# Transformer layer: two feed-forwards around forgetting, sparse and memory attention

A Trainium2 kernel in Tile, and a series of changes to it. Each change is traced through the code, then its result is given.

The kernel writes most phases as Python generators, called chains, and `_Flow.run` decides from modelled clocks of PE, ACT and DVE in which order their steps are emitted. Matrix products run on PE with operands split into a high and a low F32R part, ACT and DVE empty the PSUM banks, and the DMAs go out on the sync queue. After the first feed-forward, projection chains store queries, keys, values and index scores to DRAM tiles, and `selection` turns the scores into masks. The attention heads then run as chains in the pool `att`, while `fill` emits the gates and two of the three branches. Tile adds all semaphores, and each tag's `bufs` slots are first written in the order in which the steps were emitted.

## The inputs

The reference program's inputs, by name, type and shape:

~~~text
x: float32 [1, 1024, 1024]
mem: float32 [1, 256, 1024]
positions: int32 [1, 1024]
ffn1_norm: float32 [1, 1024]
ffn1_w_gate: float32 [1, 1024, 2816]
ffn1_w_up: float32 [1, 1024, 2816]
ffn1_w_down: float32 [1, 2816, 1024]
mix_norm: float32 [1, 1024]
mem_norm: float32 [1, 1024]
w_in: float32 [1, 1024, 6352]
b_forget: float32 [1, 8]
fox_q_norm: float32 [1, 64]
fox_k_norm: float32 [1, 64]
dsa_q_norm: float32 [1, 64]
dsa_k_norm: float32 [1, 64]
mem_q_norm: float32 [1, 128]
mem_k_norm: float32 [1, 128]
w_mem_kv: float32 [1, 1024, 1024]
w_branch: float32 [1, 3, 512, 1024]
w_out: float32 [1, 1024, 1024]
ffn2_norm: float32 [1, 1024]
ffn2_w_gate: float32 [1, 1024, 2816]
ffn2_w_up: float32 [1, 1024, 2816]
ffn2_w_down: float32 [1, 2816, 1024]
~~~

## The kernel

This version passes the check below. Parts that the changes do not touch are left out, as marked.

~~~python
import math
import numpy as np
import concourse.bass as bass
import concourse.tile as tile
from concourse import mybir
from concourse.masks import make_causal_mask, make_identity
F32 = mybir.dt.float32
F32R = mybir.dt.float32r
BF16 = mybir.dt.bfloat16
I32 = mybir.dt.int32
AF = mybir.ActivationFunctionType
OP = mybir.AluOpType
AX = mybir.AxisListType
PSUM = bass.MemoryType.PSUM
DRAM = bass.MemoryType.DRAM
P = 128
S = 1024
D = 1024
NT = S // P
NK = D // P
FF = 2816
NF = FF // P
MEM = 256
EPS = 1e-6
BIG = 1e30
TAKEN = -3e38
C_FQ, C_FK, C_FV, C_FF = 0, 512, 1024, 1536
C_DQ, C_DK, C_IQ, C_IK, C_MQ, C_G = 1544, 2056, 2184, 2696, 2768, 3280
class _Engine:
    def __init__(self, flow, eng, name):
        self._f, self._e, self._n = flow, eng, name
# ... lines 32 to 41 left out
    def _cost(self, op, n, a, k):
        if self._n == "PE":
            dt = a[2].dtype
            if op == "transpose":
# ... lines 46 to 56 left out
class _Chain:
    def __init__(self, gen, deps=(), start=0.0):
        self.gen, self.deps, self.t, self.done, self.gate, self.n = gen, list(deps), start, False, None, 0
class _Flow:
    LAT, SAME = 0.2, 0.13
    def __init__(self, nc):
        self.clk = {"PE": 0.0, "ACT": 0.0, "DVE": 0.0}
        self.t = self.dma = self.margin = 0.0
        self.T = _Engine(self, nc.tensor, "PE")
        self.A = _Engine(self, nc.scalar, "ACT")
        self.V = _Engine(self, nc.vector, "DVE")
        self.last = None
    def charge(self, eng, cost):
        wait = self.LAT if self.last != eng else 0.0 if eng == "PE" else self.SAME
        start = max(self.clk[eng], self.t + wait)
        self.clk[eng] = self.t = start + cost
        self.last = eng
    def sync(self):
        self.t = self.clk["PE"]
    def arrival(self):
        self.dma = max(self.dma, self.clk["PE"]) + 1.5
        return self.dma + 4.0
    def _step(self, c):
        self.t, self.last = max(c.t, *(d.t for d in c.deps)) if c.deps else c.t, None
        try:
            c.gate = None
            r = next(c.gen)
            c.n += 1
            if callable(r):
                c.gate, r = r, None
            c.t = self.t + self.margin if r is None else r
        except StopIteration:
            c.t, c.done = self.t, True
    def run(self, chains, width=3, filler=None, background=None, slack=0.0, pace=None, margin=0.0):
        self.margin = margin
        chains = list(chains)
        now = self.clk["PE"]
        for c in chains:
            c.t = max(c.t, now)
        while chains:
            chains = [c for c in chains if not c.done]
            if not chains:
                break
            if background is not None and not background.done and background.t <= self.clk["PE"]:
                self._step(background)
                continue
            ready = [c for c in chains[:width] if all(d.done for d in c.deps) and (c.gate is None or c.gate())]
            when = lambda c: max([c.t] + [d.t for d in c.deps])
            pick = next((c for c in ready if when(c) <= self.clk["PE"] + slack), None)
            if pick is None and filler is not None and not filler.done and (pace is None or pace()):
                filler.t = max(filler.t, 0.0)
                if filler.t <= self.clk["PE"] + slack:
                    pick = filler
            if pick is None:
                others = [c for c in (filler, background) if c is not None and not c.done]
                if ready:
                    pick = min(ready, key=when)
                elif others:
                    pick = min(others, key=when)
                else:
                    raise RuntimeError("chains wait for one another")
            self._step(pick)
        self.sync()
PACE, RESERVE = 4, 6
def trunk_layer_kernel(
    tc, x, mem, positions, ffn1_norm, ffn1_w_gate, ffn1_w_up, ffn1_w_down, mix_norm, mem_norm,
    w_in, b_forget, fox_q_norm, fox_k_norm, dsa_q_norm, dsa_k_norm, mem_q_norm, mem_k_norm,
    w_mem_kv, w_branch, w_out, ffn2_norm, ffn2_w_gate, ffn2_w_up, ffn2_w_down, out, dbg=None,
    phases=None,
):
    nc = tc.nc
    fl = _Flow(nc)
    T, A, V = fl.T, fl.A, fl.V
# ... lines 130 to 132 left out
    def plain(ap):
        return ap.bitcast(F32) if ap.dtype == F32R else ap
    def load(o, i):
        nc.sync.dma_start(plain(o), plain(i))
    def store(o, i):
        nc.sync.dma_start(plain(o), plain(i))
    def pool(name, bufs=1, **kw):
        return tc.alloc_tile_pool(name=name, bufs=bufs, reuse_waits="tile", **kw)
    dram = tc.alloc_tile_pool(name="dram", bufs=1, space=DRAM)
# ... lines 142 to 145 left out
    ident = const.tile([P, P], F32, name="ident")
    make_identity(nc, ident)
    identb = const.tile([P, P], BF16, name="identb")
    nc.vector.tensor_copy(identb, ident)
    trif = const.tile([P, P], F32, name="trif")
    make_causal_mask(nc, trif, -BIG)
    trib = const.tile([P, P], BF16, name="trib")
    nc.vector.tensor_copy(trib, trif)
    banks = {"pool": ps, "single": 4}
    def bank(name="bank"):
        return banks["pool"].tile([P, 512], F32, tag="a", name=name, bufs=banks["single"])
    def banks2(name="banks2"):
        return banks["pool"].tile([P, 1024], F32, tag="b", name=name, bufs=2)
    def repartition(single):
        banks["pool"].release()
        banks["pool"], banks["single"] = pool("ps", space=PSUM), single
    def split(high, low, v):
        A.copy(high, v)
        V.tensor_sub(low, v, high.bitcast(F32))
    def weights(src, shape, pool_=None, tag="w", bufs=3, factor=None):
        pool_ = pool_ or wp
        keep = fl.t, fl.last
        st = wp.tile(shape, F32, tag="wS", name="wS", bufs=2)
        for d, s in src if isinstance(src, list) else [(st, src)]:
            load(st[d] if isinstance(src, list) else d, s)
        wh = pool_.tile(shape, F32R, tag=tag + "H", name="wH", bufs=bufs)
        wl = pool_.tile(shape, F32R, tag=tag + "L", name="wL", bufs=bufs)
        if factor is not None:
            V.tensor_mul(st, st, factor)
        split(wh, wl, st)
        fl.t, fl.last = keep
        return wh, wl
    def rsqrt_mean(tp, v, n):
        shape = list(v.shape)
        V.tensor_scalar(v, v, 1.0 / n, EPS, op0=OP.mult, op1=OP.add)
        y = tp.tile(shape, F32, tag="rs_y", name="rs_y", bufs=3)
        a = tp.tile(shape, F32, tag="rs_a", name="rs_a", bufs=3)
# ... lines 183 to 192 left out
    def gain_row(tp, g):
        t = tp.tile([P, D], F32, tag="gain_row", name="gain_row", bufs=1)
        load(t, g[0].partition_broadcast(P))
        return t
    def norm_rows(tp, row, gain, uh, ul, t):
        sq = tp.tile([P, D], F32, tag="nsq", name="nsq", bufs=2)
        v = tp.tile([P, 1], F32, tag="nv", name="nv", bufs=3)
        A.activation(sq, row, AF.Square, accum_out=v)
        y = rsqrt_mean(tp, v, D)
        V.scalar_tensor_tensor(sq, row, y[:, 0:1], gain, op0=OP.mult, op1=OP.mult)
        yield
        for c in range(2):
            pt = bank("nT")
            for k in range(4):
                T.transpose(pt[:, k * P:(k + 1) * P], sq[:, (4 * c + k) * P:(4 * c + k + 1) * P], ident)
            keep = fl.t
            hs = uh[:, 4 * c:4 * c + 4, t * P:(t + 1) * P]
            ls = ul[:, 4 * c:4 * c + 4, t * P:(t + 1) * P]
            split(hs, ls, pt.rearrange("p (k t) -> p k t", k=4))
            if c == 0:
                fl.t = keep
    def mm3(pt, terms, first, last):
        n = len(terms)
        for i, (a, b) in enumerate(terms):
            T.matmul(pt, a, b, start=first and i == 0, stop=last and i == n - 1)
    class Block:
        def __init__(self, bp, srcs, ncols, bufs=5, tag="b", out=None):
            self.bp, self.srcs, self.ncols, self.bufs, self.tag, self.out = bp, srcs, ncols, bufs, tag, out
            self.ws, self.ready = [None] * len(srcs), [0.0] * len(srcs)
        def fetch(self, n=None):
            kper = 1024 // self.ncols
            for j in range(len(self.srcs) if n is None else min(n, len(self.srcs))):
                if self.ws[j] is None:
                    self.ws[j] = weights(self.srcs[j], [P, kper, self.ncols], self.bp, self.tag, self.bufs)
                    self.ready[j] = fl.arrival()
        def step(self, uh, ul, t, consume, after=None):
            self.fetch()
            if fl.clk["PE"] < self.ready[0]:
                yield self.ready[0]
            if after is not None:
                after.fetch(self.bufs - len(self.srcs))
            pt = self.out(t) if self.out else bank("tm")
            kper = 1024 // self.ncols
            for k in range(NK):
# ... lines 237 to 239 left out
                mm3(pt[:, :self.ncols], [(a, wh), (a, wl), (b, wh)], k == 0, k == NK - 1)
                if after is not None and k % kper == kper - 1:
                    after.fetch(self.bufs - len(self.srcs) + k // kper + 1)
            yield from consume(t, pt)
    def col_srcs(w, c0, ncols):
        kper = 1024 // ncols
        return [
            w[i * kper * P:(i + 1) * kper * P, c0:c0 + ncols].rearrange("(k p) f -> p k f", p=P)
            for i in range(NK // kper)
        ]
    def block_chains(blocks, uh, ul, nt, deps=None):
        cs = []
        for i, (b, consume) in enumerate(blocks):
            nxt = blocks[i + 1][0] if i + 1 < len(blocks) else None
            for t in range(getattr(consume, "first", 0), nt):
                cs.append(chain(b.step(uh, ul, t, consume, nxt if t == nt - 1 else None),
                                deps[t] if deps and i == 0 else getattr(consume, "deps", ())))
        return cs
    class FeedForward:
        def __init__(self, tp, uh, ul, h, w_gate, w_up, w_down):
            self.tp, self.uh, self.ul, self.h = tp, uh, ul, h
            self.w = (w_gate[0], w_up[0], w_down[0])
            self.got = {}
# ... lines 263 to 277 left out
        def act(self, pts, c, hh, hl):
            sl = slice(c * 512, (c + 1) * 512)
            s = self.tp.tile([P, 512], F32, tag="silu", name="silu", bufs=2)
            A.activation(s, pts[0][:, sl], AF.Silu)
            V.tensor_mul(s, s, pts[1][:, sl])
            split(hh[:, sl], hl[:, sl], s)
        def hid_tiles(self):
            return [self.tp.tile([P, S], F32R, tag=n, name=n, bufs=3) for n in ("hh", "hl")]
# ... lines 286 to 294 left out
        def hidden(self, f, ahead):
# ... lines 296 to 301 left out
            return hh, hl
        def down(self, t, pts, fs, hs, wide=False):
            sl = slice(t * P, (t + 1) * P)
            ws = [self.fetch(2, f) for f in fs]
# ... lines 306 to 319 left out
                def ahead(f=f):
                    if f + 1 < NF:
                        self.fetch(0, f + 1)
                    if f % 2:
                        self.fetch(2, f - 1)
                        self.fetch(2, f)
# ... lines 326 to 333 left out
        def last(self, t, then):
            self.down(t, [bank("dn"), bank("dn")], (NF - 2, NF - 1), self.hs[-2:])
            yield from then(t)
    def scratch(name, shape):
        return dram.tile(shape, F32, name=name)
# ... lines 339 to 355 left out
    mask_s = dram.tile([NT, P, S], BF16, name="mask_s")
    def head_norm(tp, pt, nh, bufs=4):
        hd = 512 // nh
        sq = tp.tile([P, 512], F32, tag="hx", name="hsq", bufs=bufs)
        A.activation(sq, pt, AF.Square)
        v = tp.tile([P, nh], F32, tag="hv", name="hv", bufs=3)
# ... lines 362 to 368 left out
    def turn(tp, xn, scale=None):
# ... lines 370 to 372 left out
        th = tp.tile([P, 4, P], F32R, tag="th", name="th", bufs=2)
        tl = tp.tile([P, 4, P], F32R, tag="tl", name="tl", bufs=2)
# ... lines 375 to 381 left out
    def store_pairs(dst, t, parts):
        for i, th in enumerate(parts):
            store(dst[i].rearrange("(a b) d t -> (b d) a t", b=2)[:, :, t * P:(t + 1) * P], th)
    def mem_keys(tp):
        def consume(t, pt):
            xn = head_norm(tp, pt, 4, 2)
            yield
            for i, v in enumerate(turn(tp, xn)):
                store(km_s[:, :, i].rearrange("h p m -> p h m")[:, :, t * P:(t + 1) * P], v)
        return consume
    def mem_values(tp):
        def consume(t, pt):
            th = tp.tile([P, 4, P], F32R, tag="th", name="th", bufs=2)
            tl = tp.tile([P, 4, P], F32R, tag="tl", name="tl", bufs=2)
# ... lines 396 to 400 left out
    def rope_tables(tmp, pi, cs, sn, ang, k, r):
        pf = tmp.tile([P, NT], F32, name="pos_f")
        inv = tmp.tile([P, 32], F32, name="inv_freq")
# ... lines 404 to 414 left out
        for dst, shift in ((sn, 0.0), (cs, 0.25)):
# ... lines 416 to 421 left out
            if shift:
                V.tensor_scalar_add(r, r, math.pi / 2)
            V.tensor_scalar(r, r, 3.1415925, -3.1415925, op0=OP.min, op1=OP.max)
            A.activation(dst, r, AF.Sin)
    def gained_tables(cs, sn, gr, cg, sg):
        for a in range(2):
            ga = gr[:, a * 32:(a + 1) * 32].unsqueeze(1).to_broadcast([P, NT, 32])
            gb = gr[:, (1 - a) * 32:(2 - a) * 32].unsqueeze(1).to_broadcast([P, NT, 32])
            V.tensor_tensor(cg[:, :, a], cs, ga, op=OP.mult)
            V.tensor_tensor(sg[:, :, a], sn, gb, op=OP.mult)
        V.tensor_scalar_mul(sg[:, :, 0], sg[:, :, 0], -1.0)
    def rotate(tp, o, xv, cv, sv0, sv1, n, op1=OP.add):
        t2 = tp.tile([P, n, 2, 32], F32, tag="hx", name="rot2", bufs=4)
# ... lines 435 to 442 left out
    def log_sigmoid(z, parts):
        a, e, s2, q = parts
        V.scalar_tensor_tensor(a, z, -1.0, z, op0=OP.mult, op1=OP.max)
        A.activation(e, a, AF.Exp, scale=-1.0)
        V.tensor_scalar_add(a, e, 2.0)
# ... lines 448 to 457 left out
    class Gates:
        def __init__(self, uh, ul):
            self.u, self.got, self.tp = (uh, ul), {}, None
        def fetch(self, d):
            if d < 24 and d not in self.got:
                c0 = C_G + d * P
                self.got[d] = weights(w_in[:, c0:c0 + P].rearrange("(k p) f -> p k f", p=P), [P, NK, P])
        def work(self):
            uh, ul = self.u
            self.fetch(0)
            self.fetch(1)
            for d in range(24):
                self.fetch(d + 2)
                wh, wl = self.got.pop(d)
                for c in range(2):
                    sl = slice(c * 512, (c + 1) * 512)
# ... lines 474 to 480 left out
                    sg = self.tp.tile([P, 512], F32, tag="sg", name="sg", bufs=2)
# ... lines 482 to 484 left out
    def select(sp, t):
        n = (t + 1) * P
        wk = sp.tile([P, S], F32, tag="work", name="wk", bufs=3)[:, :n]
        load(wk, sc_s[t][:, :n])
        fl.t += 4.0
        yield
        junk = sp.tile([P, S], BF16, tag="junk", name="junk", bufs=1)[:, :n]
        m, k, fm, nf = [sp.tile([P, 1], I32, tag=nm, name=nm, bufs=3) for nm in ("sm", "sk", "sf", "sn")]
        cnt = sp.tile([P, 1], F32, tag="scnt", name="scnt", bufs=3)
        V.memset(m, 0)
        thr = 511.0 - n
        A.activation(junk, wk, AF.Sign, accum_out=cnt)
        V.tensor_scalar(k, cnt, thr, -1.0, op0=OP.is_ge, op1=OP.mult)
        V.tensor_scalar(fm, k, 0x7FFFFFFF, None, op0=OP.bitwise_xor)
        for b in range(30, -1, -1):
            V.scalar_tensor_tensor(nf, m, 1 << b, fm, op0=OP.bitwise_or, op1=OP.bitwise_xor)
            yield
            A.activation(junk, wk, AF.Sign, bias=nf.bitcast(F32)[:, 0:1], accum_out=cnt)
            V.tensor_scalar(k, cnt, thr, float(1 << b), op0=OP.is_ge, op1=OP.mult)
            V.tensor_tensor(m, m, k, op=OP.bitwise_or)
        V.tensor_tensor(nf, m, fm, op=OP.bitwise_xor)
        V.tensor_scalar(nf, nf, -2147483648, None, op0=OP.bitwise_xor)
        lo = nf.bitcast(F32)
        y = sp.tile([P, S], BF16, tag="sy", name="sy", bufs=1)[:, :n]
        q = sp.tile([P, S], BF16, tag="sq", name="sq", bufs=1)[:, :n]
        c2 = sp.tile([P, 4], F32, tag="sc2", name="sc2", bufs=2)
        V.tensor_scalar(y, wk, lo[:, 0:1], 0.0, op0=OP.is_gt, op1=OP.add, accum_out=c2[:, 0:1])
        yield
        V.tensor_scalar(y, wk, lo[:, 0:1], 3e38, op0=OP.is_le, op1=OP.mult)
        V.tensor_tensor_reduce(out=q, in0=y, in1=wk, scale=1.0, scalar=3e38, op0=OP.add, op1=OP.min,
                               accum_out=c2[:, 1:2])
        yield
        V.tensor_scalar(c2[:, 0:1], c2[:, 0:1], 255.5, None, op0=OP.is_gt)
        V.copy_predicated(lo, c2[:, 0:1].bitcast(I32), c2[:, 1:2])
        V.tensor_scalar(y, wk, lo[:, 0:1], 0.0, op0=OP.is_gt, op1=OP.add, accum_out=c2[:, 2:3])
        V.tensor_scalar(c2[:, 3:4], c2[:, 2:3], -1.0, 256.0, op0=OP.mult, op1=OP.add)
        yield
        V.tensor_scalar(q, wk, lo[:, 0:1], None, op0=OP.is_equal)
        yield
        one = sp.tile([P, 1], F32, tag="one", name="one", bufs=1)
        V.memset(one, 1.0)
        V.tensor_tensor_scan(wk, one.to_broadcast([P, n]), q, 0.0, OP.mult, OP.add)
        yield
        V.scalar_tensor_tensor(q, wk, c2[:, 3:4], q, op0=OP.is_le, op1=OP.mult)
        V.tensor_tensor(y, y, q, op=OP.add)
        mk = sp.tile([P, S], BF16, tag="mk", name="mk", bufs=1)[:, :n]
        V.tensor_scalar(mk, y, 1.0, BIG, op0=OP.subtract, op1=OP.mult)
        store(mask_s[t][:, :n], mk)
        yield
    def store_sums(tp, sums, dst):
        V.reciprocal(sums, sums)
        yield
        rt = bank("rT")
        T.transpose(rt[0:8, 0:P], sums, ident)
        rs = tp.tile([8, P], F32, tag="rs", name="rs", bufs=2)
        V.tensor_copy(rs, rt[0:8, 0:P])
        store(dst, rs)
    def head64(tp, operands, bias, tri, dst, rdst, tags=None):
        qs, kh, kl, v, there = operands()
        sums = tp.tile([P, NT], F32, tag="sums", name="sums", bufs=3)
        fl.t = max(fl.clk["PE"], there)
        yield
        def scores(ch):
            prs = []
            for t in (2 * ch, 2 * ch + 1):
                n = (t + 1) * P
                q = qs[:, t * P:(t + 1) * P]
                tag, bufs = ("ns", 4) if tags is None or ch % 2 == 0 else (tags[t % 2], 2)
                ns = tp.tile([P, S], F32, tag=tag, name="ns", bufs=bufs)[:, :n]
                nmx = tp.tile([P, 2], F32, tag="nmx", name="nmx", bufs=4)
                parts = []
                for c0 in range(0, n, 512):
                    c1 = min(n, c0 + 512)
                    diag = tri and c1 == n
                    sp = bank("sp")[:, :c1 - c0]
                    mm3(sp, [(q, kh[:, c0:c1]), (q, kl[:, c0:c1])], True, not diag)
                    if diag:
                        T.matmul(sp[:, -P:], identb, trib, start=False, stop=True)
                    parts.append((c0, c1, sp))
                keep = fl.t
                best = 3e38
                for i, (c0, c1, sp) in enumerate(parts):
                    V.tensor_tensor_reduce(
                        out=ns[:, c0:c1], in0=sp, in1=bias(t)[:, c0:c1], scale=-0.125, scalar=best,
                        op0=OP.add, op1=OP.min, accum_out=nmx[:, i:i + 1],
                    )
                    best = nmx[:, i:i + 1]
                A.activation(ns, ns, AF.Exp, bias=best, scale=-1.0, accum_out=sums[:, t:t + 1])
                prs.append((ns, fl.t))
                if t % 2 == 0:
                    fl.t = keep
            return prs
        po, prs = None, scores(0)
        for ch in range(4):
            if tags is not None and ch < 3:
                fl.t = max(prs[0][1] - 2.5, fl.clk["PE"] - 1.0)
                yield
                ahead = scores(ch + 1)
# ... lines 583 to 587 left out
            def pv(i, w, ph, pl):
                last = i == ch
                for j, pp in enumerate((ph, pl)):
                    T.matmul(po[:, o0:o0 + 256], v[:, 2 * i], pp[:, 0:256], start=i == 0 and j == 0, stop=False)
                    q0 = P if last else 0
                    T.matmul(po[:, o0 + q0:o0 + 256], v[:, 2 * i + 1], pp[:, 256:w],
                             start=False, stop=last and j == 1)
            wait = []
            for i in range(ch + 1):
# ... lines 597 to 605 left out
                ph = tp.tile([P, 512], F32R, tag="ph", name="ph", bufs=3)
                pl = tp.tile([P, 512], F32R, tag="pl", name="pl", bufs=3)
                split(ph[:, :w], pl[:, :w], pt[:, :w])
                wait.append((fl.t, i, w, ph, pl))
                if len(wait) > 1:
                    fl.t = wait[0][0]
                    pv(*wait.pop(0)[1:])
                fl.t = max(keep, wait[0][0])
                yield
            pv(*wait.pop(0)[1:])
            if ch % 2:
                lo = tp.tile([P, 512], F32, tag="lo", name="lo", bufs=1)
                os = tp.tile([P, 512], F32, tag="os", name="os", bufs=2)
# ... lines 619 to 622 left out
            if ch < 3:
                prs = ahead if tags is not None else scores(ch + 1)
        yield from store_sums(tp, sums, rdst)
    def load_q(tp, src, h, tag="qs"):
        t = tp.tile([P, S], F32R, tag=tag, name="qs", bufs=2)
        for i in range(2):
            load(t[i * 64:(i + 1) * 64], src[i, h])
        return t
    def load_k(tp, parts):
        ks = []
        for i in range(2):
            t = tp.tile([P, S], F32R, tag=f"ks{i}", name=f"ks{i}", bufs=2)
            for b in range(2):
                load(t[b * 64:(b + 1) * 64], parts[i])
            ks.append(t)
        return ks
    def load_v(tp, src):
        t = tp.tile([P, NT, P], F32R, tag="vs", name="vs", bufs=2)
        load(t, src)
        return t
    def fox_head(tp, h):
        cb = tp.tile([P, S], F32, tag="cb", name="cb", bufs=2)
        def operands():
            r = (load_q(tp, fq_s, h), *load_k(tp, (fk_s[0, h], fk_s[1, h])), load_v(tp, fv_s[h]))
            load(cb, c_s[h].partition_broadcast(P))
            return (*r, fl.clk["PE"] + 4.0)
        yield from head64(tp, operands, lambda t: cb, True, o_s[0, h // 2][(h % 2) * 64:(h % 2 + 1) * 64], r_s[0, h])
    def sparse_head(tp, kv, masks, h, got):
        def operands():
            for i in (h, h + 1):
                if i < 8 and i not in got:
                    got[i] = load_q(tp, dq_s, i, ("qs", "qs", "cb")[i % 3]), fl.clk["PE"] + 4.0
            return (got[h][0], *kv, got[h][1])
        yield from head64(tp, operands, lambda t: masks[t], False,
                          o_s[1, h // 2][(h % 2) * 64:(h % 2 + 1) * 64], r_s[1, h],
                          (("ks0", "ks1"), ("vs", "cb"))[h % 2])
    def mem_head(tp, h):
        scale = 128.0 ** -0.5
        qh = tp.tile([P, S], F32R, tag="qs", name="qs", bufs=2)
        ql = tp.tile([P, S], F32R, tag="vs", name="vs", bufs=2)
        km = tp.tile([P, 2, MEM], F32R, tag="ks0", name="km", bufs=2)
        vm = tp.tile([P, 2, 2, P], F32R, tag="ks1", name="vm", bufs=2)
        load(qh, mq_s[0, h])
        load(ql, mq_s[1, h])
        load(km, km_s[h])
        load(vm, vm_s[h])
        sums = tp.tile([P, NT], F32, tag="sums", name="sums", bufs=3)
        fl.t = max(fl.t, fl.clk["PE"]) + 4.0
        yield
        for cp in range(2):
            po = None
            for ch in (2 * cp, 2 * cp + 1):
                prs = []
                sp = bank("spm")
                for t in (2 * ch, 2 * ch + 1):
                    sl = slice(t * P, (t + 1) * P)
                    mm3(sp[:, (t % 2) * MEM:(t % 2 + 1) * MEM],
                        [(qh[:, sl], km[:, 0]), (qh[:, sl], km[:, 1]), (ql[:, sl], km[:, 0])], True, True)
                ns = tp.tile([P, S], F32, tag="ns", name="ns", bufs=4)
                nmx = tp.tile([P, 2], F32, tag="nmx", name="nmx", bufs=4)
                V.reduce_max(nmx, sp.rearrange("p (a m) -> p a m", a=2), axis=AX.X)
                V.tensor_scalar_mul(nmx, nmx, -scale)
                for i in range(2):
                    A.activation(ns[:, i * MEM:(i + 1) * MEM], sp[:, i * MEM:(i + 1) * MEM], AF.Exp,
                                 bias=nmx[:, i:i + 1], scale=scale, accum_out=sums[:, 2 * ch + i:2 * ch + i + 1])
                yield
                pt = bank("pT")
                for kb in range(2):
                    for i in range(2):
                        T.transpose(pt[:, (2 * kb + i) * P:(2 * kb + i + 1) * P],
                                    ns[:, i * MEM + kb * P:i * MEM + (kb + 1) * P], ident)
                ph = tp.tile([P, 512], F32R, tag="ph", name="ph", bufs=3)
                pl = tp.tile([P, 512], F32R, tag="pl", name="pl", bufs=3)
                split(ph, pl, pt)
                yield
                if po is None:
                    po = bank("po")
                o0 = (ch - 2 * cp) * 256
                for kb in range(2):
                    va, vb = vm[:, 0, kb], vm[:, 1, kb]
                    ks = slice(kb * 256, (kb + 1) * 256)
                    mm3(po[:, o0:o0 + 256], [(va, ph[:, ks]), (va, pl[:, ks]), (vb, ph[:, ks])], kb == 0, kb == 1)
            os = tp.tile([P, 512], F32, tag="os", name="os", bufs=2)
            A.copy(os, po)
            store(o_s[2, h][:, cp * 512:(cp + 1) * 512], os)
        yield from store_sums(tp, sums, r_s[2, h])
    def branch(tp, n, os_, first, dst):
        got = {}
        def fetch(dp):
            if dp < 4 and dp not in got:
                got[dp] = weights(w_branch[n][:, dp * 256:(dp + 1) * 256].rearrange("(k p) f -> p k f", p=P), [P, 4, 256])
        fetch(0)
        fetch(1)
        for dp in range(4):
            fetch(dp + 2)
            wh, wl = got.pop(dp)
            for c in range(2):
                for d in (2 * dp, 2 * dp + 1):
                    ds_ = slice((d % 2) * P, (d % 2 + 1) * P)
                    sl = slice(c * 512, (c + 1) * 512)
                    g = tp.tile([P, 512], F32, tag="bg", name="bg", bufs=3)
                    load(g, g_s[n * 8 + d][:, sl])
                    if not first:
                        m = tp.tile([P, 512], F32, tag="bm", name="bm", bufs=3)
# ... lines 727 to 733 left out
                    V.scalar_tensor_tensor(g, g, 1.0, pt, op0=OP.add, op1=OP.mult)
                    if not first:
                        V.tensor_add(g, g, m)
                    if dst is None:
# ... lines 738 to 743 left out
    def o_loaded(op, n, k):
        f = op.tile([P, S], F32, tag="oR", name="oR", bufs=2)
        w = 2 if n < 2 else 1
        for b in range(w):
            load(f[b * P // w:(b + 1) * P // w],
                 r_s[n, w * k + b].rearrange("t q -> (t q)").partition_broadcast(P // w))
        return weights(o_s[n, k], [P, S], op, "o", 8, f)
    up = pool("u", side="right")
    uh = up.tile([P, NK, S], F32R, name="uh")
    ul = up.tile([P, NK, S], F32R, name="ul")
    hp = pool("h", side="right")
    h = hp.tile([P, NT, D], F32, name="h")
    nmp = pool("norm1")
    mkp = pool("memkv")
    mh = mkp.tile([P, NK, MEM], F32R, name="mh")
    ml = mkp.tile([P, NK, MEM], F32R, name="ml")
    mgain = mkp.tile([P, D], F32, name="mgain")
# ... lines 761 to 767 left out
    blocks = [(Block(mkp, col_srcs(w_mem_kv, 0, 512), 512, 4), mem_keys(mkp)),
              (Block(mkp, col_srcs(w_mem_kv, 512, 512), 512, 4), mem_values(mkp))]
    mnorm = [chain(norm_rows(nmp, rows[t], mgain, mh, ml, t)) for t in range(2)]
    def x_norm(t):
        if t >= NT - 2:
            load(h[:, t], x[t * P:(t + 1) * P, :])
        yield from norm_rows(nmp, h[:, t], gain, uh, ul, t)
    xnorm = [chain(x_norm(t), [mnorm[t - NT + 2]] if t >= NT - 2 else ()) for t in range(NT)]
    kv = block_chains(blocks, mh, ml, 2, [[c] for c in mnorm])
    order = mnorm + xnorm[:1]
    for t in range(3):
        order += kv[t:t + 1] + xnorm[t + 1:t + 2]
    fl.run(order + kv[3:] + xnorm[4:], width=3)
    mkp.release()
    nmp.release()
    tp = pool("ffn1")
    ff = FeedForward(tp, uh, ul, h, ffn1_w_gate, ffn1_w_up, ffn1_w_down)
    fl.run([chain(ff.first())])
    gfx, gfk, gmx, gmk = [vec.tile([P, 1], F32, name=n) for n in ("gfx", "gfk", "gmx", "gmk")]
    for dst, src in ((gfx, fox_q_norm), (gfk, fox_k_norm)):
        for b in range(2):
            load(dst[b * 64:(b + 1) * 64], src[0].unsqueeze(1))
# ... lines 790 to 793 left out
    bf = vec.tile([P, 8], F32, name="bf")
    load(bf, b_forget[0].partition_broadcast(P))
    g_dq, g_dk = [vec.tile([P, 64], F32, name=n) for n in ("g_dq", "g_dk")]
    load(g_dq, dsa_q_norm[0].partition_broadcast(P))
    load(g_dk, dsa_k_norm[0].partition_broadcast(P))
    pos_i = vec.tile([P, NT], I32, name="pos_i")
# ... lines 800 to 811 left out
    def narrow_out(t):
        while len(nps) < 2:
            nps.append(banks2("nar"))
        return nps[t // 4][:, (t % 4) * 256:(t % 4 + 1) * 256]
    def narrow(t, pt):
        return
        yield
    def to_mix(t):
        store(h_s[t], h[:, t])
        yield from norm_rows(tp, h[:, t], gain2, uh, ul, t)
    nb = Block(wp, narrow_srcs(), 256, 3, "w", narrow_out)
    nb.fetch()
# ... lines 824 to 826 left out
    nch = block_chains([(nb, narrow)], uh, ul, NT, [[c] for c in lastc])
    order = lastc[:3]
    for t in range(NT):
        order += [nch[t]] + lastc[t + 3:t + 4]
    fl.run(order, width=4)
    tp.release()
    hp.release()
# ... lines 834 to 838 left out
    gates.tp = sgp
    gates_f = chain(gates.work())
    cs, sn = tp.tile([P, NT, 32], F32, name="rope_cos"), tp.tile([P, NT, 32], F32, name="rope_sin")
    cgq, sgq = [tp.tile([P, NT, 2, 32], F32, name=n) for n in ("cgq", "sgq")]
    iw = tp.tile([P, NT, 8], F32, name="iw")
    ikk = [tp.tile([P, S], F32R, name=f"ikk{i}") for i in range(2)]
    mk_block = lambda c0: Block(blk, col_srcs(w_in, c0, 512), 512)
    mq_block = mk_block(C_MQ)
    mq_block.fetch()
    def prepare():
        ab = [sel.tile([P, 4, 256], F32, tag="work", name="ab", bufs=3) for _ in range(2)]
# ... lines 850 to 852 left out
        vB = tp.tile([P, NT, P], F32R, tag="iqs", name="vB", bufs=2)
        z = tmp.tile([P, NT, 8], F32, name="z")
# ... lines 855 to 860 left out
        a2 = sel.tile([P, 2, NT, 32], F32, tag="junk", name="angles", bufs=1)
        r2 = sel.tile([P, NT, 32], F32, tag="mk", name="angle_r", bufs=1)
        yield
        yield from rope_tables(tmp, pos_i, cs, sn, a2[:, 0], a2[:, 1], r2)
        yield
        gk = tp.tile([P, 2, NT, 2, 32], F32, tag="iqs", name="gained_k", bufs=2)
        gained_tables(cs, sn, g_dk, gk[:, 0], gk[:, 1])
        yield
        kk = sel.tile([P, NT, 2, 64], F32, tag="work", name="kk", bufs=3)
        csb = cs.unsqueeze(2).to_broadcast([P, NT, 2, 32])
        sq = tp.tile([P, 512], F32, tag="hx", name="hsq", bufs=4)
# ... lines 872 to 879 left out
        v = tp.tile([P, NT], F32, tag="hv", name="hv", bufs=3)
# ... lines 881 to 900 left out
        ls = sel.tile([P, 4, NT, 8], F32, tag="mk", name="ls", bufs=1)
# ... lines 902 to 906 left out
        lrow = tp.tile([8, S], F32, tag="iqs", name="lrow", bufs=2)
        crow = tp.tile([8, S], F32, tag="iqs", name="crow", bufs=2)
        one = sel.tile([P, 1], F32, tag="one", name="one", bufs=1)
# ... lines 910 to 914 left out
        tmp.release()
    prep = chain(prepare())
    sel_ready = []
    def index_queries(t, pt):
        o = tp.tile([P, 512], F32, tag="hx", name="hxn", bufs=4)
        cb = cs[:, t].unsqueeze(1).unsqueeze(1).to_broadcast([P, 8, 2, 32])
        sb = sn[:, t].unsqueeze(1).to_broadcast([P, 8, 32])
        rotate(tp, o.rearrange("p (h a d) -> p h a d", h=8, a=2), pt.rearrange("p (h a d) -> p h a d", h=8, a=2),
               cb, sb, sb, 8, OP.subtract)
        yield
        store_pairs(iq_s, t, turn(tp, o))
        yield lambda: len(sel_ready) >= t - 3
        stk = tp.tile([P, 8, P], F32R, tag="iqs", name="iqs", bufs=2)
        for i in range(2):
# ... lines 929 to 932 left out
        acc = sel.tile([P, S], F32, tag="work", name="acc", bufs=3)
        start = fl.t
        for h_ in range(8):
            fl.t = max(start, fl.clk["PE"])
            pt2 = banks2("isc")
            for c0 in range(0, n, 512):
# ... lines 939 to 944 left out
            else:
                V.scalar_tensor_tensor(acc[:, :n], pt2[:, :n], iw[:, t, h_:h_ + 1], acc[:, :n], op0=OP.mult, op1=OP.add)
            yield ready
        V.tensor_tensor(acc[:, n - P:n], acc[:, n - P:n], trib, op=OP.add)
        store(sc_s[t][:, :n], acc[:, :n])
        sel_ready.append(t)
    def selection():
        active, nxt = [], 2
        while active or nxt < NT:
            while len(active) < 2 and nxt < NT and nxt in sel_ready:
                active.append(chain(select(sel, nxt), start=fl.clk["PE"]))
                nxt += 1
            if not active:
                yield fl.clk["PE"] + 5.0
                continue
            c = min(active, key=lambda c: c.t)
            fl._step(c)
            active = [c for c in active if not c.done]
            yield min([c.t for c in active], default=fl.clk["PE"])
    index_queries.first, index_queries.deps = 2, [prep]
    sel_c = chain(selection())
    def normed(dst, nh, scale):
        def consume(t, pt):
            xn = head_norm(tp, pt, nh)
            yield
            parts = turn(tp, xn, scale)
            if nh == 8:
                store_pairs(dst, t, parts)
            else:
                for i, w in enumerate(parts):
                    store(dst[i].rearrange("h d t -> d h t")[:, :, t * P:(t + 1) * P], w)
        return consume
    def sparse_queries(t, pt):
        xn = head_norm(tp, pt, 8)
        o = tp.tile([P, 512], F32, tag="hx", name="hsq", bufs=4)
        bc = lambda a, s: a.unsqueeze(1).to_broadcast(s)
        rotate(tp, o.rearrange("p (h a d) -> p h a d", h=8, a=2), xn.rearrange("p (h a d) -> p h a d", h=8, a=2),
               bc(cgq[:, t], [P, 8, 2, 32]), bc(sgq[:, t, 0], [P, 8, 32]), bc(sgq[:, t, 1], [P, 8, 32]), 8)
        yield
        store_pairs(dq_s, t, turn(tp, o))
    def fox_values(t, pt):
        vt = tp.tile([P, 8, P], F32R, tag="iqs", name="iqs", bufs=2)
        split(vt[:, :, 0:64], vt[:, :, 64:128], pt.rearrange("p (h d) -> p h d", h=8))
        store(fv_s.rearrange("h p t d -> p h t d")[:, :, t], vt)
        return
        yield
    blocks = [(mq_block, normed(mq_s, 4, gmx[:, 0:1])), (mk_block(C_IQ), index_queries),
              (mk_block(C_FK), normed(fk_s, 8, None)), (mk_block(C_FQ), normed(fq_s, 8, gfx[:, 0:1])),
              (mk_block(C_FV), fox_values), (mk_block(C_DQ), sparse_queries)]
    chains = block_chains(blocks, uh, ul, NT)
    fl.run(chains[:2] + [prep] + chains[2:], width=5, filler=gates_f, background=sel_c, margin=0.5)
    tp.release()
    blk.release()
    while gates_f.n % 2:
        fl._step(gates_f)
    repartition(8)
    tp = pool("att")
    masks = []
    right = {"up": up}
    def finish(c):
        keep, keep_clk = (fl.t, fl.last), dict(fl.clk)
        while not c.done:
            fl._step(c)
        (fl.t, fl.last), fl.clk = keep, keep_clk
    def fill():
        yield from gates_f.gen
        finish(sel_c)
        sgp.release()
        sel.release()
        up.release()
        op = right["op"] = pool("o", side="right")
        os_ = []
        for k in range(4):
            os_.append(o_loaded(op, 2, k))
            yield fl.clk["PE"] + 2.0
        yield from branch(op, 2, os_, True, None)
        os_ = []
        for k in range(4):
            while not foxes[2 * k + 1].done:
                yield fl.clk["PE"] + 1.0
            os_.append(o_loaded(op, 0, k))
            yield fl.clk["PE"] + 2.0
        for t in branch(op, 0, os_, False, None):
            if len(b_os) < 4 and sparses[2 * len(b_os) + 1].done:
                b_os.append(o_loaded(op, 1, len(b_os)))
            yield t
    shared, b_os, q_got = [], [], {}
    def sparse_operands():
        for t in range(NT):
            masks.append(tp.tile([P, (t + 1) * P], BF16, name=f"mask{t}"))
            if t < 2:
                if t:
                    V.memset(masks[t][:, :P], 0.0)
                V.tensor_copy(masks[t][:, t * P:], trib)
            else:
                load(masks[t], mask_s[t][:, :(t + 1) * P])
        shared.extend((*load_k(tp, (dk_s[0], dk_s[1])), load_v(tp, vB_s)))
    def sparse_chain(i):
        if i == 0:
            finish(sel_c)
            sparse_operands()
        else:
            yield lambda: len(shared) > 0
        yield from sparse_head(tp, shared, masks, i, q_got)
    mems = [chain(mem_head(tp, i)) for i in range(4)]
    foxes = [chain(fox_head(tp, i)) for i in range(8)]
    sparses = [chain(sparse_chain(i)) for i in range(8)]
    fill_c = chain(fill())
    heads = mems + foxes + sparses
    left = 2 * 24 * 2 - gates_f.n + 40
    total = 4 * 10 + 8 * 16 + 8 * 20
    def pace():
        return fill_c.n <= min(left * (sum(c.n for c in heads) / total) + PACE, left - RESERVE)
    fl.run(heads, width=2, filler=fill_c, background=sel_c, pace=pace)
    op = right["op"]
    tp.release()
    up = pool("u2")
    uh = up.tile([P, NK, S], F32R, name="uh2")
    ul = up.tile([P, NK, S], F32R, name="ul2")
    tp = pool("merge")
    def last_branch():
        while len(b_os) < 4:
            b_os.append(o_loaded(op, 1, len(b_os)))
        yield fl.clk["PE"] + 8.0
        yield lambda: fill_c.done
        yield from branch(tp, 1, b_os, False, (uh, ul))
    fl.run([chain(last_branch())], filler=fill_c)
    while not fill_c.done:
        fl._step(fill_c)
    tp.release()
    op.release()
    repartition(4)
    hp = pool("h2", side="right")
    h = hp.tile([P, NT, D], F32, name="h2")
# ... lines 1079 to 1083 left out
    def residual(half):
        def consume(t, pt):
            hv = h[:, t, half * 512:(half + 1) * 512]
            V.tensor_add(hv, hv, pt)
            if half:
                yield from norm_rows(tp, h[:, t], gain3, uh, ul, t)
        return consume
    blocks = [(Block(blk, col_srcs(w_out, i * 512, 512), 512), residual(i)) for i in range(2)]
    fl.run(block_chains(blocks, uh, ul, NT), width=4)
    blk.release()
    tp.release()
    tp = pool("ffn2")
    ff = FeedForward(tp, uh, ul, h, ffn2_w_gate, ffn2_w_up, ffn2_w_down)
    fl.run([chain(ff.first())])
    ff.middle()
    def to_out(t):
        store(out[t * P:(t + 1) * P, :], h[:, t])
        return
        yield
    fl.run([chain(ff.last(t, to_out)) for t in range(NT)])
    tp.release()
    hp.release()
# ... lines 1106 to 1111 left out
_INS = ["x", "mem", "positions", "ffn1_norm", "ffn1_w_gate", "ffn1_w_up", "ffn1_w_down", "mix_norm", "mem_norm",
        "w_in", "b_forget", "fox_q_norm", "fox_k_norm", "dsa_q_norm", "dsa_k_norm", "mem_q_norm", "mem_k_norm",
        "w_mem_kv", "w_branch", "w_out", "ffn2_norm", "ffn2_w_gate", "ffn2_w_up", "ffn2_w_down"]
def kernel(**inputs):
    import concourse.bacc as bacc
    from concourse.bass_utils import run_bass_kernel_spmd
    nc = bacc.Bacc("TRN2", target_bir_lowering=False, num_devices=1)
    arrays, args = {}, []
    for name in _INS:
        a = np.ascontiguousarray(inputs[name])
        arrays["in_" + name] = a
        args.append(nc.dram_tensor("in_" + name, a.shape, mybir.dt.from_np(a.dtype), kind="ExternalInput").ap())
    args.append(nc.dram_tensor("out_0", (1, S, D), F32, kind="ExternalOutput").ap())
# ... lines 1125 to 1129 left out
~~~

## The check

Each version is built for the chip and then run in the instruction-level simulator with its race detector on. The run must end, and the outputs must be finite and agree with the reference within bounds. A version can fail by a data race (a PSUM bank conflict among them), a semaphore race, a deadlock, NaN or inf, wrong values, a read of memory that it has not written, or a refusal by the build. The simulator fills memory that was never written with NaN and refuses most reads of bytes that still belong to an earlier tile. Tile gives a tile its slot at its first write; tiles of one tag take their slots in the order in which the code first writes them, while other ready work may be reordered; a deadlock over slots is found when the kernel is built.

## Change 1, to the kernel above

~~~diff
--- before.py
+++ after.py
@@ -117,7 +117,8 @@
                     raise RuntimeError("chains wait for one another")
             self._step(pick)
         self.sync()
-PACE, RESERVE = 4, 6
+LAG = 1
+PACE, RESERVE = 4, 4
 def trunk_layer_kernel(
     tc, x, mem, positions, ffn1_norm, ffn1_w_gate, ffn1_w_up, ffn1_w_down, mix_norm, mem_norm,
     w_in, b_forget, fox_q_norm, fox_k_norm, dsa_q_norm, dsa_k_norm, mem_q_norm, mem_k_norm,
@@ -540,9 +541,9 @@
         V.tensor_copy(rs, rt[0:8, 0:P])
         store(dst, rs)
     def head64(tp, operands, bias, tri, dst, rdst, tags=None):
-        qs, kh, kl, v, there = operands()
+        qs, kh, kl, v = operands()
         sums = tp.tile([P, NT], F32, tag="sums", name="sums", bufs=3)
-        fl.t = max(fl.clk["PE"], there)
+        fl.t = max(fl.t, fl.clk["PE"]) + 4.0
         yield
         def scores(ch):
             prs = []
@@ -645,15 +646,10 @@
         def operands():
             r = (load_q(tp, fq_s, h), *load_k(tp, (fk_s[0, h], fk_s[1, h])), load_v(tp, fv_s[h]))
             load(cb, c_s[h].partition_broadcast(P))
-            return (*r, fl.clk["PE"] + 4.0)
+            return r
         yield from head64(tp, operands, lambda t: cb, True, o_s[0, h // 2][(h % 2) * 64:(h % 2 + 1) * 64], r_s[0, h])
-    def sparse_head(tp, kv, masks, h, got):
-        def operands():
-            for i in (h, h + 1):
-                if i < 8 and i not in got:
-                    got[i] = load_q(tp, dq_s, i, ("qs", "qs", "cb")[i % 3]), fl.clk["PE"] + 4.0
-            return (got[h][0], *kv, got[h][1])
-        yield from head64(tp, operands, lambda t: masks[t], False,
+    def sparse_head(tp, kv, masks, h):
+        yield from head64(tp, lambda: (load_q(tp, dq_s, h, ("qs", "qs", "cb")[h % 3]), *kv), lambda t: masks[t], False,
                           o_s[1, h // 2][(h % 2) * 64:(h % 2 + 1) * 64], r_s[1, h],
                           (("ks0", "ks1"), ("vs", "cb"))[h % 2])
     def mem_head(tp, h):
@@ -774,10 +770,8 @@
         yield from norm_rows(nmp, h[:, t], gain, uh, ul, t)
     xnorm = [chain(x_norm(t), [mnorm[t - NT + 2]] if t >= NT - 2 else ()) for t in range(NT)]
     kv = block_chains(blocks, mh, ml, 2, [[c] for c in mnorm])
-    order = mnorm + xnorm[:1]
-    for t in range(3):
-        order += kv[t:t + 1] + xnorm[t + 1:t + 2]
-    fl.run(order + kv[3:] + xnorm[4:], width=3)
+    fl.run(mnorm + xnorm[:2] + kv[:1] + xnorm[2:4] + kv[1:2] + xnorm[4:5] + kv[2:3] + xnorm[5:6] + kv[3:] + xnorm[6:],
+           width=3)
     mkp.release()
     nmp.release()
     tp = pool("ffn1")
@@ -992,7 +986,7 @@
               (mk_block(C_FK), normed(fk_s, 8, None)), (mk_block(C_FQ), normed(fq_s, 8, gfx[:, 0:1])),
               (mk_block(C_FV), fox_values), (mk_block(C_DQ), sparse_queries)]
     chains = block_chains(blocks, uh, ul, NT)
-    fl.run(chains[:2] + [prep] + chains[2:], width=5, filler=gates_f, background=sel_c, margin=0.5)
+    fl.run(chains[:2] + [prep] + chains[2:], width=5, filler=gates_f, background=sel_c, margin=1.0)
     tp.release()
     blk.release()
     while gates_f.n % 2:
@@ -1028,7 +1022,7 @@
             if len(b_os) < 4 and sparses[2 * len(b_os) + 1].done:
                 b_os.append(o_loaded(op, 1, len(b_os)))
             yield t
-    shared, b_os, q_got = [], [], {}
+    shared, b_os = [], []
     def sparse_operands():
         for t in range(NT):
             masks.append(tp.tile([P, (t + 1) * P], BF16, name=f"mask{t}"))
@@ -1045,17 +1039,17 @@
             sparse_operands()
         else:
             yield lambda: len(shared) > 0
-        yield from sparse_head(tp, shared, masks, i, q_got)
+        yield from sparse_head(tp, shared, masks, i)
     mems = [chain(mem_head(tp, i)) for i in range(4)]
     foxes = [chain(fox_head(tp, i)) for i in range(8)]
     sparses = [chain(sparse_chain(i)) for i in range(8)]
     fill_c = chain(fill())
     heads = mems + foxes + sparses
     left = 2 * 24 * 2 - gates_f.n + 40
-    total = 4 * 10 + 8 * 16 + 8 * 20
+    total = 4 * 8 + 16 * 15
     def pace():
         return fill_c.n <= min(left * (sum(c.n for c in heads) / total) + PACE, left - RESERVE)
-    fl.run(heads, width=2, filler=fill_c, background=sel_c, pace=pace)
+    fl.run(heads, width=3, filler=fill_c, background=sel_c, pace=pace)
     op = right["op"]
     tp.release()
     up = pool("u2")
~~~

The change drops the query lookahead from `sparse_head`, simplifies `head64`'s start time, reorders the opening chains, raises `margin`, lowers `total` and `RESERVE`, and runs `heads` at `width=3`. Two things are to be checked: whether three open heads can always obtain their two-buffer `qs` tiles without a circular wait through `ns` or bank slots, and whether `foxes[2 * k + 1].done` implies both heads that `o_loaded` reads are stored.

`heads` begins with `mems`, all with the same starting `t`. Under `width=3`, `run` steps `mems[0]`, `mems[1]` and `mems[2]` in turn. Each first step loads one tile of `qs`, `vs`, `ks0` and `ks1`, tags with `bufs=2`, so the loads of `mems[2]` wait. An earlier head reads its `qh` up to the scores of `ch` 3.

`mems[0]` then emits its first `bank("spm")` and ends on ACT, so its `t` passes `clk["PE"]`. `mems[1]` does the same, and `pick` reaches `mems[2]`, which emits its own `spm` in tag `a`. First writes of a tag keep code order, so the banks for the later rounds of `mems[0]` and `mems[1]` stand behind it, although `repartition(8)` gives eight. That `spm` needs `qh` and `km` of `mems[2]`. Those need a slot of an earlier head, and that head needs the banks behind `spm`. The circle is closed.

The second place holds: paired fox heads run equal steps, clocks do not fall from one head step to the next (`finish` restores the values it found), and the even head comes first in `ready`.

Verdict: it deadlocks.

Result: the version deadlocked.

~~~text
DeadlockException: Deadlock detected!
Tile wH_9119 (needed by I-9121, InstTensorCopy from kernel.py::40) is waiting for a slot of tag 'wH' (without tag= or offset=, a tile's tag is its name) of pool 'wp' (bufs=3); all of that tag's slots are held by wH_6708, wH_8722, wH_8917.
Tile qs_8824 (needed by I-8828, InstDMACopy from kernel.py::137) is waiting for a slot of tag 'qs' (without tag= or offset=, a tile's tag is its name) of pool 'att' (bufs=2); all of that tag's slots are held by qs_8806, qs_8815.
Tile vs_8825 (needed by I-8829, InstDMACopy from kernel.py::137) is waiting for a slot of tag 'vs' (without tag= or offset=, a tile's tag is its name) of pool 'att' (bufs=2); all of that tag's slots are held by vs_8807, vs_8816.
[cut]
~~~

## Change 2, to the kernel above

~~~diff
--- before.py
+++ after.py
@@ -774,10 +774,8 @@
         yield from norm_rows(nmp, h[:, t], gain, uh, ul, t)
     xnorm = [chain(x_norm(t), [mnorm[t - NT + 2]] if t >= NT - 2 else ()) for t in range(NT)]
     kv = block_chains(blocks, mh, ml, 2, [[c] for c in mnorm])
-    order = mnorm + xnorm[:1]
-    for t in range(3):
-        order += kv[t:t + 1] + xnorm[t + 1:t + 2]
-    fl.run(order + kv[3:] + xnorm[4:], width=3)
+    fl.run(mnorm + xnorm[:2] + kv[:1] + xnorm[2:4] + kv[1:2] + xnorm[4:5] + kv[2:3] + xnorm[5:6] + kv[3:] + xnorm[6:],
+           width=3)
     mkp.release()
     nmp.release()
     tp = pool("ffn1")
~~~

The change reorders the opening chains so that more `xnorm` chains precede each `kv` chain, still at `width=3`. Two things are to be checked: whether the norm chains sharing the window can always obtain the two `nsq` slots and the banks their transposes need, and whether the second `kv` block's weights can take `mkp`'s four slots per tag only after `kv[1]` has its reads of the first block's.

A `norm_rows` chain writes its `nsq` tile in the first step and reads it last in the transposes of the second. With `width=3`, three chains can stand open over `bufs=2`, so a third `A.activation(sq, row, AF.Square, accum_out=v)` waits. It waits for an older chain's second step, which takes no `nsq` and is emitted before the waiting chain's own transposes, since the older chain is first in `ready` with no later `t`. That step takes two `nT` banks and empties them with `split` into tiles that are never reallocated. The slot therefore comes back without the waiting chain.

`col_srcs(w_mem_kv, 0, 512)` has four sources, so one block fills the four slots of each tag. `kv[1]` carries `after`; `self.bufs - len(self.srcs)` is 0, so it fetches tiles one to four behind the matmuls of `k` 1, 3, 5 and 7.

`kv[2]` can call `fetch` earlier, but it then yields to its block's `ready[0]`, which `arrival` sets later than the first block's. `kv[1]` is listed ahead, and `mnorm[1]` ahead of every `xnorm`. So the `tm` bank of `kv[1]` precedes that of `kv[2]`, and its reads are never stuck behind it.

Verdict: it passes the check.

Result: the version passed the check.

## Change 3, to the kernel above

~~~diff
--- before.py
+++ after.py
@@ -992,7 +992,7 @@
               (mk_block(C_FK), normed(fk_s, 8, None)), (mk_block(C_FQ), normed(fq_s, 8, gfx[:, 0:1])),
               (mk_block(C_FV), fox_values), (mk_block(C_DQ), sparse_queries)]
     chains = block_chains(blocks, uh, ul, NT)
-    fl.run(chains[:2] + [prep] + chains[2:], width=5, filler=gates_f, background=sel_c, margin=0.5)
+    fl.run(chains[:2] + [prep] + chains[2:], width=5, filler=gates_f, background=sel_c, margin=1.0)
     tp.release()
     blk.release()
     while gates_f.n % 2:
~~~

The change raises `margin` from 0.5 to 1.0 in the projection run, so a chain that yields nothing is resumed later and the emission order shifts. Two things are to be checked: whether chains holding `hx` tiles across a yield can always get the banks and slots that release them, and whether `acc` and `wk` tiles, first written in the new order, can always obtain the three `work` slots.

A projection chain carries at most one `hx` tile over its yield: `xn` in `normed`, `o` in `index_queries` and `sparse_queries`; `prep` carries one too, `sq`. The following `turn` reads `xn` or `o` last, and `rotate` reads `sq` last. `width=5` bounds the open chains whatever `margin` is. With k tiles carried, at most 5 − k chains hold a `tm` bank while waiting for `hx`. For k of two or more, that is at most three of four banks, so a `turn` gets a bank and frees a slot. For k of one or zero, three slots are free, enough for `xn`, `o` and `rot2` of one step, and steps are emitted whole.

`index_queries.deps` holds `prep`, so `acc` follows the `work` tiles of `prepare`. The gate `len(sel_ready) >= t - 3` leaves two `acc` open, and `len(active) < 2` leaves two `wk`. One of four can wait on three slots. A waiting `acc` meets at least two `wk` holders, and `select` uses neither banks nor `acc`. A waiting `wk` leaves each `acc` holder free to reach its `store`. Either way a holder ends by itself, and a slot returns.

Verdict: it passes the check.

Result: the version passed the check.

## Change 4, to the kernel above

This one passes the check and is taken as given; a later change starts from it.

~~~diff
--- before.py
+++ after.py
@@ -1052,7 +1052,7 @@
     fill_c = chain(fill())
     heads = mems + foxes + sparses
     left = 2 * 24 * 2 - gates_f.n + 40
-    total = 4 * 10 + 8 * 16 + 8 * 20
+    total = 4 * 8 + 16 * 15
     def pace():
         return fill_c.n <= min(left * (sum(c.n for c in heads) / total) + PACE, left - RESERVE)
     fl.run(heads, width=2, filler=fill_c, background=sel_c, pace=pace)
~~~

## Change 5, on top of change 4

~~~diff
--- before.py
+++ after.py
@@ -1055,7 +1055,7 @@
     total = 4 * 8 + 16 * 15
     def pace():
         return fill_c.n <= min(left * (sum(c.n for c in heads) / total) + PACE, left - RESERVE)
-    fl.run(heads, width=2, filler=fill_c, background=sel_c, pace=pace)
+    fl.run(heads, width=3, filler=fill_c, background=sel_c, pace=pace)
     op = right["op"]
     tp.release()
     up = pool("u2")
~~~

The change widens the window over `heads` from two chains to three. Two things are to be checked: whether `foxes[2 * k + 1].done` and its `sparses` counterpart still imply that the even head of the pair has stored what `o_loaded` reads, and whether a third open head can obtain its tiles under two-buffer tags such as `qs` without holding a place in `ns` or bank order that an earlier head needs.

Both heads of a pair run the same steps, save that `sparses[1]` first yields a gate that `sparses[0]` opens, and the even one enters the window first. The clocks in `charge` never fall, and `finish` puts back the values it found, so at an equal step of `head64` its `t` is no later, and it stands earlier in `ready`. The odd head cannot overtake it at `width=3`, and `done` still covers both.

The third open head is `mems[2]`. All `mems` start with one `t`, so `run` takes the first step of `mems[0]`, `mems[1]` and `mems[2]` in turn. Each loads a tile of `qs`, `vs`, `ks0` and `ks1`. With `bufs=2`, the third set gets no slot until an earlier head has read `qh` for `ch` 3.

After its first scores `mems[0]` waits on ACT, then `mems[1]` does, and `pick` takes `mems[2]`. Its `bank("spm")` enters tag `a` ahead of the later banks of both earlier heads. Order, not the count of eight banks, now binds: those banks wait for this `spm`, the `spm` for `qh` and `km`, and these for slots the earlier heads keep until they get those banks. Nothing in the circle can move.

Verdict: it deadlocks.

Result: the version deadlocked.

~~~text
DeadlockException: Deadlock detected!
Tile wH_9288 (needed by I-9290, InstTensorCopy from kernel.py::40) is waiting for a slot of tag 'wH' (without tag= or offset=, a tile's tag is its name) of pool 'wp' (bufs=3); all of that tag's slots are held by wH_6726, wH_8735, wH_8933.
Tile qs_8830 (needed by I-8834, InstDMACopy from kernel.py::136) is waiting for a slot of tag 'qs' (without tag= or offset=, a tile's tag is its name) of pool 'att' (bufs=2); all of that tag's slots are held by qs_8812, qs_8821.
Tile vs_8831 (needed by I-8835, InstDMACopy from kernel.py::136) is waiting for a slot of tag 'vs' (without tag= or offset=, a tile's tag is its name) of pool 'att' (bufs=2); all of that tag's slots are held by vs_8813, vs_8822.
[cut]
~~~

## Change 6, on top of change 2

~~~diff
--- before.py
+++ after.py
@@ -117,7 +117,8 @@
                     raise RuntimeError("chains wait for one another")
             self._step(pick)
         self.sync()
-PACE, RESERVE = 4, 6
+LAG = 1
+PACE, RESERVE = 4, 4
 def trunk_layer_kernel(
     tc, x, mem, positions, ffn1_norm, ffn1_w_gate, ffn1_w_up, ffn1_w_down, mix_norm, mem_norm,
     w_in, b_forget, fox_q_norm, fox_k_norm, dsa_q_norm, dsa_k_norm, mem_q_norm, mem_k_norm,
@@ -540,9 +541,9 @@
         V.tensor_copy(rs, rt[0:8, 0:P])
         store(dst, rs)
     def head64(tp, operands, bias, tri, dst, rdst, tags=None):
-        qs, kh, kl, v, there = operands()
+        qs, kh, kl, v = operands()
         sums = tp.tile([P, NT], F32, tag="sums", name="sums", bufs=3)
-        fl.t = max(fl.clk["PE"], there)
+        fl.t = max(fl.t, fl.clk["PE"]) + 4.0
         yield
         def scores(ch):
             prs = []
@@ -645,15 +646,10 @@
         def operands():
             r = (load_q(tp, fq_s, h), *load_k(tp, (fk_s[0, h], fk_s[1, h])), load_v(tp, fv_s[h]))
             load(cb, c_s[h].partition_broadcast(P))
-            return (*r, fl.clk["PE"] + 4.0)
+            return r
         yield from head64(tp, operands, lambda t: cb, True, o_s[0, h // 2][(h % 2) * 64:(h % 2 + 1) * 64], r_s[0, h])
-    def sparse_head(tp, kv, masks, h, got):
-        def operands():
-            for i in (h, h + 1):
-                if i < 8 and i not in got:
-                    got[i] = load_q(tp, dq_s, i, ("qs", "qs", "cb")[i % 3]), fl.clk["PE"] + 4.0
-            return (got[h][0], *kv, got[h][1])
-        yield from head64(tp, operands, lambda t: masks[t], False,
+    def sparse_head(tp, kv, masks, h):
+        yield from head64(tp, lambda: (load_q(tp, dq_s, h, ("qs", "qs", "cb")[h % 3]), *kv), lambda t: masks[t], False,
                           o_s[1, h // 2][(h % 2) * 64:(h % 2 + 1) * 64], r_s[1, h],
                           (("ks0", "ks1"), ("vs", "cb"))[h % 2])
     def mem_head(tp, h):
@@ -990,7 +986,7 @@
               (mk_block(C_FK), normed(fk_s, 8, None)), (mk_block(C_FQ), normed(fq_s, 8, gfx[:, 0:1])),
               (mk_block(C_FV), fox_values), (mk_block(C_DQ), sparse_queries)]
     chains = block_chains(blocks, uh, ul, NT)
-    fl.run(chains[:2] + [prep] + chains[2:], width=5, filler=gates_f, background=sel_c, margin=0.5)
+    fl.run(chains[:2] + [prep] + chains[2:], width=5, filler=gates_f, background=sel_c, margin=1.0)
     tp.release()
     blk.release()
     while gates_f.n % 2:
@@ -1026,7 +1022,7 @@
             if len(b_os) < 4 and sparses[2 * len(b_os) + 1].done:
                 b_os.append(o_loaded(op, 1, len(b_os)))
             yield t
-    shared, b_os, q_got = [], [], {}
+    shared, b_os = [], []
     def sparse_operands():
         for t in range(NT):
             masks.append(tp.tile([P, (t + 1) * P], BF16, name=f"mask{t}"))
@@ -1043,7 +1039,7 @@
             sparse_operands()
         else:
             yield lambda: len(shared) > 0
-        yield from sparse_head(tp, shared, masks, i, q_got)
+        yield from sparse_head(tp, shared, masks, i)
     mems = [chain(mem_head(tp, i)) for i in range(4)]
     foxes = [chain(fox_head(tp, i)) for i in range(8)]
     sparses = [chain(sparse_chain(i)) for i in range(8)]
~~~

The change loads each sparse query in its own head instead of one head ahead, computes `head64`'s start time locally, lowers `RESERVE` to 4 and raises the projection `margin` to 1.0. Two things are to be checked: whether `load_q` and the odd heads' `ns` tiles can share the two `cb` slots without a circular wait, and whether projection chains holding `hx` tiles can always obtain the banks that release them.

`("qs", "qs", "cb")[h % 3]` puts the queries of heads 2 and 5 in `cb`. Odd heads write `ns` there for `t` 3 and 7, when `ch` is odd and `tags[t % 2]` is `"cb"`. `width=2` opens neighbours only, since sparse heads run equal rounds and the earlier is first in `ready`, with a `t` no later at the same round. Pairs 1, 2 and 2, 3 need one query and one `ns`. Pairs 4, 5 and 5, 6 need the query and the `ns` of head 5. The other pairs need no more than one. The `t` 3 tile is consumed in round 1, before round 2 emits `scores(3)` with the `t` 7 tile. So two slots always suffice, and no circle forms.

A projection chain carries at most one `hx` tile, `xn` or `o`, over its yield to `turn`, and `prep` carries one, `sq`, to `rotate`. With k carried, `width=5` leaves at most 5 − k `tm` banks waiting for `hx`. At k of two or more, these are at most three of the four banks, so a `turn` gets a bank and frees its slot. At k of one or zero, three slots are free for the `xn`, `o` and `rot2` of a step. `margin` alters neither count.

Verdict: it passes the check.

Result: the version passed the check.
